# A change to a kernel

A Trainium2 kernel in Tile. Each change is traced through the code before it is run; then its result is given, and at the end why.

## The inputs

From the reference program:

~~~python
D_MODEL = 1024
BATCH = 1
SEQ = 256
DEPTH = 2
GRID_W = 64
CTX_LEN = 256
HEAD_DIM = 64
A_HEADS = 8
A_KV_HEADS = 2
B_HEADS = 8
NB_KH_MAX = 8
NB_KW = 16
C_HEADS = 16
C_KV_HEADS = 2
C_WINDOW = 128
Q_BLOCK = 128
D_FF = 2816
CONV_W = 3
ROPE_THETA = 10000.0
LN_EPS = 1e-5
RMS_EPS = 1e-6
NEG = -1e30
DN_ALPHA = (2 * DEPTH) ** 0.25
DN_BETA = (8 * DEPTH) ** -0.25
N_EVEN = (DEPTH + 1) // 2
N_ODD = DEPTH // 2
A_Q = A_HEADS * HEAD_DIM
A_KV = A_KV_HEADS * HEAD_DIM
B_W = B_HEADS * HEAD_DIM
EVEN_IN = A_Q + 2 * A_KV + 3 * B_W
EVEN_MIX = A_Q + B_W
C_Q = C_HEADS * HEAD_DIM
C_KV = C_KV_HEADS * HEAD_DIM
ODD_IN = C_Q + 2 * C_KV
ODD_MIX = C_Q
CHUNK = 64
EPS = 1e-6
MLA_HEADS = 6
MLA_Q_RANK = 256
MLA_KV_RANK = 128
MLA_NOPE = 64
MLA_ROPE = 32
MLA_V = 64
DIFF_HEADS = 6
DIFF_QK = 32
DIFF_V = 2 * DIFF_QK
CH_HEADS = 4
CH_HD = 64
CH_LEFT = 8
CH_BAND = (CH_LEFT + 1) * CHUNK
REL_MAX = 256
N_REL = REL_MAX + CHUNK
MLA_WIDTH = MLA_HEADS * MLA_V
DIFF_WIDTH = DIFF_HEADS * DIFF_V
def setup_inputs(seed=0):
    out = dict(first_inputs(seed))
    for name, value in second_inputs(seed + 1).items():
        if name != "x":
            out[name + "_2"] = value
    return out
def setup_inputs(seed=0):
    import zlib
    import numpy as np
    out = dict(_drawn_inputs(seed))
    spreads = {}
    factors = {'ev_q_gain': 8.0,
     'ev_k_gain': 8.0,
     'ev_rpb': 8.0,
     'od_sink': 8.0,
     'ffn_conv_b': 6.391,
     'attn_norm_2': 4.201,
     'mla_q_norm_2': 8.0,
     'mla_kv_norm_2': 6.359,
     'diff_norm_2': 32.078,
     'mla_out_norm_2': 23.999,
     'chunk_out_norm_2': 26.579,
     'ffn_norm_2': 7.429,
     'ffn_conv_b_2': 6.984,
     'final_norm_2': 26.992}
    for name, (base, spread) in spreads.items():
        noise = np.random.default_rng([zlib.crc32(name.encode()), seed]).standard_normal(out[name].shape)
        drawn = base * np.exp(spread * noise) if base else spread * noise
        out[name] = __import__('jax').numpy.asarray(drawn.astype(out[name].dtype))
    for name, factor in factors.items():
        out[name] = (out[name] * factor).astype(out[name].dtype)
    return out
~~~

## The kernel

This version passes the check below. Parts that the changes do not touch are left out, as marked.

~~~python
import math
from contextlib import ExitStack
import numpy as np
import concourse.bass as bass
import concourse.tile as tile
from concourse import mybir
from concourse._compat import with_exitstack
F32 = mybir.dt.float32
F32R = mybir.dt.float32r
I32 = mybir.dt.int32
AF = mybir.ActivationFunctionType
ALU = mybir.AluOpType
AX = mybir.AxisListType
P = 128
DM = 1024
# ... lines 16 to 20 left out
def host_constants():
    t = np.arange(256)
    row, col = (t // 64).astype(np.float32), (t % 64).astype(np.float32)
    half = 32
    inv = (np.float32(10000.0) ** (-np.arange(0, half, 2, dtype=np.float32) / np.float32(half))).astype(np.float32)
# ... lines 26 to 53 left out
def kernel_body(ctx: ExitStack, tc: tile.TileContext, I, out, dbg=None):
# ... lines 55 to 58 left out
    stat = ctx.enter_context(tc.tile_pool(name="stat", bufs=1))
    ring = ctx.enter_context(tc.tile_pool(name="ring", bufs=1))
# ... lines 61 to 68 left out
    def work_phase(**bufs):
        if work_pool[0] is not None:
# ... lines 71 to 85 left out
    def sm(shape, dt=F32, r=None):
        return wtile(r if r in nwork else "s", shape, dt)
    def at(shape, dt=F32R):
        return stream.tile([P] + list(shape), dt, tag="a", bufs=8, name=nm("a"))
    def xt():
        return stream.tile([P, DM], F32, tag="x", bufs=4, name=nm("x"))
    def st(n, use, bufs=2):
        return stat.tile([P, n], F32, tag=use, bufs=bufs, name=nm(use))
    BANKS = dict(acc=4, t=3, o=1)
    def pt(tag="t"):
        tag = "acc" if tag == "s" else tag
        return psum.tile([P, 512], F32, tag=tag, bufs=BANKS[tag], name=nm("ps_" + tag))
    first = ExitStack()
    const1 = first.enter_context(tc.tile_pool(name="const1", bufs=1))
    work_phase(b=5, kb=4, vb=2, pd=2, bb=2, bh=2, xr=2, s=7)
# ... lines 101 to 114 left out
    def TT(o, a, b, op, e=None):
        (e or nc.vector).tensor_tensor(o, a, b, op=op)
# ... lines 117 to 122 left out
    def araw(shape):
        return const1.tile([P] + shape, F32, tag="wa", bufs=2, name=nm("wa"))
    def wload(src, r0, nr, c0, w, own=None):
        nload[0] += 1
        since[0] += 1
        def new(c, dt):
            if own and c != "r":
                return wtile(own, [nr, w], dt)
            if since[0] >= 10 and since[0] % 5 == 0 and "uh" in nwork:
                return wtile("u" + c, [nr, w], dt)
            return ring.tile([P, nr, w], dt, tag="w" + c, bufs=RING[c], name=nm("w" + c))
        raw, hi, lo = new("r", F32), new("h", F32R), new("l", F32R)
        last_load[0] = nc.sync.dma_start(raw, src[r0:r0 + P * nr, c0:c0 + w].rearrange("(k p) f -> p k f", p=P))
        nc.scalar.copy(hi, raw)
        pool = on_pool.pop(0) if on_pool else nload[0] % share[0] == 0
        TT(lo, raw, f(hi), ALU.subtract, nc.gpsimd if pool else None)
        return hi, lo
    class ActT:
# ... lines 141 to 143 left out
        def hi(self, kc, sl=slice(None)):
            return self.tiles[kc // self.npk][:, kc % self.npk, 0, sl]
        def lo(self, kc, sl=slice(None)):
            return self.tiles[kc // self.npk][:, kc % self.npk, 1, sl]
    def tok(t):
        return slice(t * P, (t + 1) * P)
    def prod_tok(act, nkc, src, c0, w, toks, use, own=None):
        per = max(1, min(nkc, 1024 // w))
        while nkc % per:
            per -= 1
        toks = list(toks)
        steps = list(range(0, nkc, per))
        wts = {}
        for t0 in range(0, len(toks), 2):
            ps = {t: pt("acc") for t in toks[t0:t0 + 2]}
            for k0 in steps:
                if t0 == 0:
                    wts[k0] = wload(src, k0 * P, per, c0, w, own if k0 in steps[-2:] else None)
                if k0 in steps[:-2]:
                    prod_part(act, nkc, ps, k0, per, *wts[k0], w)
            for t in ps:
                for k0 in steps[-2:]:
                    prod_part(act, nkc, {t: ps[t]}, k0, per, *wts[k0], w)
                use(t, ps[t])
# ... lines 168 to 204 left out
    nc.scalar.activation(cth, ps[:, 0:16], AF.Tanh, scale=0.5)
# ... lines 206 to 209 left out
    def cols(dst, rows, n):
        r = sm([128], r="tb" if "tb" in nwork else "ad")
# ... lines 212 to 226 left out
    def ada_load(l, n, tags=("wa", "wa")):
        raws = []
        for q, tag in enumerate(tags):
            raw = araw([4, 256]) if tag == "wa" else wtile(tag, [4, 256], F32)
            nc.sync.dma_start(raw, I["ada_w"][l, q * 512:q * 512 + 512, n * 256:n * 256 + 256]
                              .rearrange("(k p) f -> p k f", p=P))
            raws.append(raw)
        return raws
    def ada_chunk(l, n, bank="acc", bank2="t", raws=None):
        raws = raws or ada_load(l, n)
        kind, quarter = n // 4, n % 4
        gi = 2 * l + (0 if kind == 2 else 1) if kind in (2, 5) else 0
        sh = 32 - 2 * gi
        p_ = pt(bank)
        for q in range(2):
            for j in range(4):
                nc.tensor.matmul(p_[32 * j:32 * j + 32, 0:256], cTw[:, 4 * q + j, sh:sh + 32], raws[q][:, j, :],
                                 start=(q == 0), stop=(q == 1))
        if kind in (2, 5):
            g = gates[:, quarter * 256:quarter * 256 + 256]
            TT(g, p_[:, 0:256], g, ALU.add)
            if quarter == 3:
                gate_rows(l, kind // 3)
            return
        a = sm([256], r="ad")
        nc.scalar.copy(a, p_[:, 0:256])
        pending.append(lambda: ada_columns(l, kind, quarter, a, bank2))
    pending = []
    def ada_columns(l, kind, quarter, a, bank2):
        p2 = pt(bank2)
# ... lines 257 to 268 left out
    def settle(n=None):
        for _ in range(len(pending) if n is None else n):
            pending.pop(0)()
# ... lines 272 to 284 left out
    GB = c1([3, 2, 8, 2], F32, "GB")
    def make_gb(idx, lnrow, l, ks, kb):
# ... lines 287 to 291 left out
        TT(GB[:, idx, 0], s1, gb, ALU.mult)
        TT(GB[:, idx, 1], s1, bb, ALU.mult)
        TT(GB[:, idx, 1], GB[:, idx, 1], sh, ALU.add)
    def actT_piece(dst, pairs, affine, t0, k2, bank="t"):
        sl = slice(t0, t0 + 256)
        p_ = pt(bank)
# ... lines 298 to 302 left out
        if affine(0)[1] is None:
# ... lines 304 to 309 left out
        tf = sm([2, 256], r="tf")
        m, a = affine(2 * k2)
        nc.scalar.activation(tf[:, 0], pv[:, 0], AF.Identity, bias=a, scale=m)
        m, a = affine(2 * k2 + 1)
        nc.vector.tensor_scalar(tf[:, 1], pv[:, 1], m, a, op0=ALU.mult, op1=ALU.add)
        def split():
            if dst.npk == 2:
                nc.scalar.copy(dst.tiles[k2][:, :, 0, :], tf)
                TT(dst.tiles[k2][:, :, 1, :], tf, f(dst.tiles[k2][:, :, 0, :]), ALU.subtract)
            else:
                for kk in range(2):
                    kc = 2 * k2 + kk
                    nc.scalar.copy(dst.hi(kc, sl), tf[:, kk])
                    TT(dst.lo(kc, sl), tf[:, kk], f(dst.hi(kc, sl)), ALU.subtract)
        return split
    def to_actT(dst, pairs, affine, t0=0, bank="t"):
        split = None
        with ordered(DVE, ACT):
            for k2 in range(4):
                nxt = actT_piece(dst, pairs, affine, t0, k2, bank)
                if split:
                    split()
                split = nxt
            split()
    xT = ActT(8, 512)
    W = I["ev_w_in"][0]
    acc0 = {t: pt("acc") for t in (2, 3, 0, 1)}
    xin = [xt() for _ in range(4)]
    rooms = [("wa", "wa"), ("kb", "kb"), ("kb", "kb"), ("b", "b"), ("b", "b"), ("vb", "vb"), ("wa", "wa"), ("kb", "kb")]
    raws, wq = {}, {}
    def load(what, quarter):
        cq = slice(quarter * 256, quarter * 256 + 256)
        if what == "a":
            for kind in range(2):
                raws[quarter, kind] = ada_load(0, 4 * kind + quarter, rooms.pop(0))
        elif what == "x":
            for t, x in enumerate(xin):
                nc.sync.dma_start(x[:, cq], (I["x"] if t < 2 else I["ctx"])[0, (t % 2) * P:(t % 2 + 1) * P, cq])
        else:
            wq[quarter] = wload(W, quarter * 256, 2, 0, 384)
    for quarter, loads in enumerate(('a0 x0 w0', 'a1 x1 w1', 'a2 x2 a3 w2', 'x3 w3')):
        for ld in loads.split():
            load(ld[0], int(ld[1]))
        for kind in range(2):
            ada_chunk(0, 4 * kind + quarter, "o", raws=raws[quarter, kind])
            settle()
        for w in range(2):
            actT_piece(xT, xin[2 * w:2 * w + 2],
                       lambda kc: (mcol[:, 0, 1, kc, w:w + 1], mcol[:, 0, 0, kc, w:w + 1]), 256 * w, quarter)()
        prod_part(xT, 8, acc0, 2 * quarter, 2, *wq[quarter], 384)
    lncol = c1([64], F32, "lncol")
    cols(lncol, [r128(I["ln_g"], "l s (k p) -> (l s k) p"), r128(I["ln_b"], "l s (k p) -> (l s k) p")], 64)
    lngc = lncol[:, 0:32].rearrange("p (a k) -> p a k", k=8)
    lnbc = lncol[:, 32:64].rearrange("p (a k) -> p a k", k=8)
    gates = c1([DM], F32, "gates")
    nc.gpsimd.memset(gates, 0.0)
    for l in range(2):
        for gi, kind in enumerate((2, 5)):
            r = 2 * (2 * l + gi)
            nc.sync.dma_start(
                gates[r:r + 2, :], I["ada_b"][l:l + 1, kind * DM:(kind + 1) * DM].to_broadcast([2, DM]))
    fillers = [(0, n) for n in range(8, 24)] + [(1, n) for n in range(24)]
    def filler(n=1, bank="acc", bank2="t"):
        for _ in range(n):
            if fillers:
                n_ = len(pending)
                ada_chunk(*fillers.pop(0), bank, bank2)
                settle(n_)
    maskB = c1([256], F32, "maskB")
    nc.sync.dma_start(maskB, I["k_once"][:, 0:256])
    maskW = c1([2, 256], F32R, "maskW")
    cm = ct([384], F32R, "cm")
    for dst, o, w in ((maskW.rearrange("p b k -> p (b k)"), 256, 512), (cm, 768, 384)):
        r_ = sm([w])
        nc.sync.dma_start(r_, I["k_once"][:, o:o + w])
        nc.scalar.copy(dst, r_)
    perm64_r = c1([P], F32R, "perm64_r")
    nc.scalar.copy(perm64_r, perm64)
    def stack_split(stage, src, nh, scale, hi_first):
        o = 0 if hi_first else 64
        hi, lo = stage[:, :, o:o + 64], stage[:, :, 64 - o:128 - o]
        nc.scalar.mul(hi, src, scale)
        STT(lo, src, scale, f(hi), ALU.mult, ALU.subtract)
    def k_split(nh, src, scale):
        d, lo = sm([nh, 128], F32R, r="ks"), sm([nh * 64], F32R, r="ks")
        nc.scalar.mul(d.rearrange("p h (a d) -> p h a d", a=2), src.unsqueeze(2).to_broadcast([P, nh, 2, 64]), scale)
        STT(lo.rearrange("p (h d) -> p h d", d=64), src, scale, f(d[:, :, 0:64]), ALU.mult, ALU.subtract)
        return d, lo
    def k_transposed(src, nh, kk_dst, klo_dst, scale=1.0):
        d, lo = k_split(nh, src, scale)
        p_ = pt()
        for i in range(nh):
            tr_r(p_[:, i * P:(i + 1) * P], d[:, i, :])
        pv = p_.rearrange("p (h q) -> p h q", q=P)
        for dst, a, b in kk_dst:
            ev(dst, pv[:, a:b, :])
        p_ = pt()
        for i in range(nh // 2):
            tr_r(p_[:, i * P:(i + 1) * P], lo[:, i * P:(i + 1) * P])
        ev(klo_dst, p_[:, 0:nh // 2 * P].rearrange("p (h q) -> p h q", q=P))
    def transposes(pd, nk, heads_n):
        nkb = nk // P
        res = []
        per = 4 // nkb
        for h0 in range(0, heads_n, per):
            hs = list(range(h0, min(heads_n, h0 + per)))
            p_ = pt()
            for i, h in enumerate(hs):
                for kb in range(nkb):
                    o = (i * nkb + kb) * P
                    tr(p_[:, o:o + P], pd[:, h, kb * P:(kb + 1) * P])
# ... lines 421 to 423 left out
            for i, h in enumerate(hs):
                res.append(d[:, i * nkb * P:(i + 1) * nkb * P].rearrange("p (k q) -> p k q", k=nkb))
# ... lines 426 to 441 left out
    class HeadsT:
        def __init__(self, nt, halves):
            self.tiles = {(t, hf): new() for t in range(nt) for hf, new in enumerate(halves)}
        def half(self, t, hf):
            return self.tiles[t, hf].rearrange("p (k a t) -> p k a t", k=4, a=2)
        def hi(self, kc, sl):
            return self.half(sl.start // P, kc // 4)[:, kc % 4, 0, :]
        def lo(self, kc, sl):
            return self.half(sl.start // P, kc // 4)[:, kc % 4, 1, :]
# ... lines 451 to 465 left out
    def rope(dst, src, nh, t, alloc):
        c = cosT[:, t, :].unsqueeze(1).to_broadcast([P, nh, 64])
        tmp = alloc([nh, 64], r="nr")
        sv = src.rearrange("p h (a b i) -> p h a b i", a=2, b=2)
        tv = tmp.rearrange("p h (a b i) -> p h a b i", a=2, b=2)
# ... lines 471 to 475 left out
        TT(dst, dst, tmp, ALU.add)
# ... lines 477 to 489 left out
        rs = st(nh, "nr_rs", 3)
# ... lines 491 to 500 left out
    def q_stage(t, qn, heads_):
        n = len(heads_)
        sq_ = wtile("pd", [n, 128], F32R)
# ... lines 504 to 523 left out
    filler()
    prod_tok(xT, 8, W, 384, 384, (2, 3, 0, 1), use_a1)
    filler()
    yT = HeadsT(4, [lambda: stream.tile([P, DM], F32R, tag="x", bufs=4, name=nm("y")), lambda: at([DM])])
    def attn_l0(qb, pairs, score, v_of, dst):
# ... lines 529 to 533 left out
        for i0 in range(0, n, per):
            hs_ = [h for pr in pairs[i0:i0 + per] for h in pr]
            nh = len(hs_)
            pd = wtile("pd", [nh, nk], F32)
# ... lines 538 to 540 left out
            for i, h in enumerate(hs_):
                score(h, view(i), slice(k0, k0 + nk))
# ... lines 543 to 545 left out
            for i in range(nh):
                j = (i % 2) * per + i // 2
                o = 2 * i0 + i
                nc.scalar.activation(pd[:, i, :], view(i), AF.Exp, bias=nmx[:, j:j + 1], accum_out=rsum[:, o:o + 1])
            pts = transposes(pd, nk, nh)
# ... lines 551 to 553 left out
        rs = st(2 * n, "a_rs")
        nc.vector.reciprocal(rs, rsum)
        o_norm(ops, n, rs, dst)
    def project_b(g):
        qk = []
        for kind in range(2):
            wts = [wload(W, k * 512, 4, 768 + 512 * kind + 256 * g, 256) for k in range(2)]
            for pr in range(2):
                p_ = pt("acc")
                for kc in range(8):
                    hi, lo = (w[:, kc % 4, pr * P:(pr + 1) * P] for w in wts[kc // 4])
                    nc.tensor.matmul(p_, hi, xT.hi(kc), start=(kc == 0), stop=False)
                    nc.tensor.matmul(p_, hi, xT.lo(kc), start=False, stop=False)
                    nc.tensor.matmul(p_, lo, xT.hi(kc), start=False, stop=(kc == 7))
# ... lines 568 to 571 left out
                qk.append(d)
        v = wtile("vb", [4, 256], F32)
        prod_tok(xT, 8, W, 1792 + 256 * g, 256, (2, 3, 0, 1), lambda t, p_: ev(v[:, t, :], p_[:, 0:256]))
# ... lines 575 to 588 left out
    def attend_a(qb):
# ... lines 590 to 593 left out
        attn_l0(qb, [(0, 1), (2, 3), (4, 5), (6, 7)], score,
                lambda h, kb: vA[:, kb, (h // 4) * 64:(h // 4) * 64 + 64], yT.half(qb, 0))
    def attend_b(qb, g, qs, ks_, v):
        bias = {pr: load_bias(g, qb, pr) for pr in range(2)} if qb < 2 else None
        def score(h, o, ks):
# ... lines 599 to 602 left out
            nc.tensor.matmul(o, q[:, 1, :], k[:, 0, :], start=False, stop=bias is None)
            if bias:
                nc.tensor.matmul(o[:, 0:256], perm64_r, bias[pr][:, 0, h % 2, :], start=False, stop=False)
                nc.tensor.matmul(o[:, 0:256], perm64_r, bias[pr][:, 1, h % 2, :], start=False, stop=True)
        attn_l0(qb, [(0, 1), (2, 3)], score, lambda h, kb: v[:, kb, h * 64:h * 64 + 64],
                yT.half(qb, 1)[:, 2 * g:2 * g + 2])
    b0 = project_b(0)
    filler(1)
    for qb in (2, 3, 0, 1):
        attend_a(qb)
        filler(1)
    b1 = project_b(1)
    filler(1)
    for qb in (2, 3, 0, 1):
        attend_b(qb, 0, *b0)
        filler(1)
    for qb in (2, 3, 0, 1):
        attend_b(qb, 1, *b1)
        filler(1)
    make_gb(0, 0, 0, 3, 2)
    def bcrow(a, tag="b", scale=None):
        g = wtile(tag, [DM], F32)
        nc.sync.dma_start(g, a.to_broadcast([P, DM]))
        if scale:
            nc.scalar.mul(g, g, scale)
        return g
    def ln_token(halves, xres, gate):
        tt = bt([DM])
        stats = stat.tile([P, 2, 6], F32, tag="bn", bufs=4, name=nm("bn"))
        for hh in range(2):
            sl = slice(hh * 512, hh * 512 + 512)
            TT(tt[:, sl], halves[hh], gate[:, sl], ALU.mult)
            STT(tt[:, sl], xres[:, sl], ALPHA, tt[:, sl], ALU.mult, ALU.add)
            nc.vector.bn_stats(stats[:, hh, :], tt[:, sl])
        mv = st(2, "ln_mv")
        nc.vector.bn_aggr(mv, stats)
        ve = st(1, "ln_ve")
        nc.vector.tensor_scalar(ve, mv[:, 1:2], 1e-5, None, op0=ALU.add)
        rs = st(1, "ln_rs")
        rsqrt(rs, ve)
        nmr = st(1, "ln_nmr")
        STT(nmr, mv[:, 0:1], -1.0, rs, ALU.mult, ALU.mult)
        nc.scalar.activation(tt, tt, AF.Identity, bias=nmr, scale=rs)
        return tt
    def ln_res(xh, lg, lb, e=None, o=None):
        r = xt() if o is None else o
# ... lines 649 to 655 left out
        wr = r128(I[cw][l], "j (k p) -> (j k) p")
        cols(taps[:, li, 0:128], [wr[0:128, :]], 128)
        cols(taps[:, li, 128:176], [wr[128:132, :], r128(I[cb][l:l + 1], "o (k p) -> (o k) p")], 48)
    def ffn_up(li, T, act, wup, s, causal, mid=None):
# ... lines 660 to 663 left out
        def open_half(nme, base):
            wt = [wload(wup, k * 512, 4, base + s * 256, 256) for k in range(2)]
            return wt, [pt()[:, 0:T], pt("t" if nme == "a" else "o")[:, 0:T]]
        def products(wt, bk, fb, sg):
            sl = slice(sg * 256, sg * 256 + 256)
# ... lines 669 to 682 left out
        for nme, base in halves:
            wt, bk = opened[nme] if mid else open_half(nme, base)
            acc = [sm([512], r="ac") for _ in range(2)] if T == 512 else [sm([512], r="ac")]
            accs[nme] = acc
            for fb in range(2):
# ... lines 688 to 691 left out
                a_ = acc[fb] if T == 512 else acc[0][:, fb * 256:fb * 256 + 256]
                c, offs = (2, ((1, 1), (0, 2))) if causal else (1, ((0, 1), (2, -1)))
                nc.scalar.activation(a_, bk[fb], AF.Identity, bias=w[3], scale=w[c])
# ... lines 695 to 701 left out
        for a, g in zip(accs["a"], accs["g"]):
            th = sm([512], r="ac")
            nc.scalar.activation(th, g, AF.Tanh, scale=0.5)
# ... lines 705 to 709 left out
            for k in range(npk):
                res.append(lambda part, t, h=h, k=k: h[:, part, k * T + t * P:k * T + (t + 1) * P])
        return res
    def ffn(li, T, act, wup, wdn, causal, mid=None, before_last=None, last=None, hook=None):
        if T == 256:
            ngroup = max(2, nwork.get("wd", 0) // 2)
            acc = {(t, h): pt("acc") for t in range(2) for h in range(2)}
            hs = {}
            def load_down(ff):
                return wload(wdn, ff * P, 1, 0, 1024, "wd" if ff >= 22 - nwork.get("wd", 0) // 2 else None)
            def down_mm(t, hf, ff, hi, lo, first=True, second=True):
                h, sl, o = hs[ff], slice(hf * 512, hf * 512 + 512), acc[t, hf]
# ... lines 722 to 737 left out
                                down_mm(t, hf, ff, *wt[ff])
                        for hfs in ((0, 1),) if t == 0 else ((0,), (1,)):
                            for part in range(2):
                                for hf in hfs:
                                    for ff in ffs[-2:]:
                                        down_mm(t, hf, ff, *wt[ff], part == 0, part == 1)
            for s in range(11):
                hs[2 * s], hs[2 * s + 1] = ffn_up(li, T, act, wup, s, causal)
                if s == 2 and hook:
                    hook()
                if s > 1:
                    down(2 * s - 4)
                    down(2 * s - 3)
            for ff in range(18, 22 - ngroup):
                down(ff)
            down_last(range(22 - ngroup, 22))
            return acc
        parts = [(0, 6), (6, 12), (12, 18), (18, 22)]
        hs = {}
        ysb = []
        def down_part(ip):
            f0, f1 = parts[ip]
            for hf in range(2):
                sl = slice(hf * 512, hf * 512 + 512)
                acc = [pt("acc") for _ in range(4)]
                for f2 in range(f0, f1, 2):
                    hi, lo = wload(wdn, f2 * P, 2, hf * 512, 512)
                    for t in range(4):
                        for k in range(2):
                            h = hs[f2 + k]
                            nc.tensor.matmul(acc[t], h(0, t), hi[:, k, :], start=(f2 + k == f0), stop=False)
                            nc.tensor.matmul(acc[t], h(0, t), lo[:, k, :], start=False, stop=False)
                            nc.tensor.matmul(acc[t], h(1, t), hi[:, k, :], start=False, stop=(f2 + k == f1 - 1))
                for t in range(4):
                    if ip == 0:
                        ev(ysb[t][:, sl], acc[t])
                    else:
# ... lines 775 to 781 stand in the diff
                    for ff in range(f0, f1):
                        hi, lo = wts[hf, f0 + (ff - f0) // 2 * 2]
                        k, h = (ff - f0) % 2, hs[ff]
                        nc.tensor.matmul(o, h(0, t), hi[:, k, :], start=(ff == f0), stop=False)
                        nc.tensor.matmul(o, h(0, t), lo[:, k, :], start=False, stop=False)
                        nc.tensor.matmul(o, h(1, t), hi[:, k, :], start=False, stop=(ff == f1 - 1))
                use(pair, acc)
        for ip, (f0, f1) in enumerate(parts):
            for s in range(f0 // 2, f1 // 2):
                hs[2 * s], hs[2 * s + 1] = ffn_up(li, T, act, wup, s, causal, mid if s == 0 else None)
                if s == 0:
                    ysb.extend(bt([DM]) for _ in range(4))
                else:
                    filler(2 if s in (1, 4) else 1, "acc", "acc")
            if ip == len(parts) - 1:
                down_last(lambda pair, acc: last(ysb, pair, acc))
                break
            down_part(ip)
            for f0_ in range(f0, f1):
                hs.pop(f0_)
            if ip == len(parts) - 2:
                make_gb(1, 1, 1, 1, 0)
                before_last(ysb)
    g2 = [bcast_gate(0, 0, w, "kb") for w in range(2)]
    def x_half(t, hf):
        x = wtile("xr", [512], F32)
        src = I["x"] if t < 2 else I["ctx"]
        nc.sync.dma_start(x, src[0, (t % 2) * P:(t % 2 + 1) * P, hf * 512:hf * 512 + 512])
        return x
    Wo = I["ev_w_out"][0]
    tts = [bt([DM]) for _ in range(4)]
    bns = [stat.tile([P, 2, 6], F32, tag="bn", bufs=4, name=nm("bn")) for _ in range(4)]
    def ln_half(tt, bn, src, hf, gate, x, scaled=None):
        sl = slice(hf * 512, hf * 512 + 512)
        TT(tt[:, sl], src, gate[:, sl], ALU.mult)
        if scaled:
            TT(tt[:, sl], tt[:, sl], x, ALU.add, scaled)
        else:
            STT(tt[:, sl], x, ALPHA, tt[:, sl], ALU.mult, ALU.add)
        nc.vector.bn_stats(bn[:, hf, :], tt[:, sl])
    def ln_stats(bn):
        mv = st(2, "ln_mv")
        nc.vector.bn_aggr(mv, bn)
        ve = st(1, "ln_ve")
        nc.vector.tensor_scalar(ve, mv[:, 1:2], 1e-5, None, op0=ALU.add)
# ... lines 827 to 839 stand in the diff
    for hf in range(2):
        prod_tok(yT, 8, Wo, hf * 512, 512, (2, 3, 0, 1),
                 lambda t, p_: ln_half(tts[t], bns[t], p_, hf, g2[t // 2], x_half(t, hf)))
    for w in (1, 0):
        with ordered(DVE):
            for t in (2 * w, 2 * w + 1):
                ln_finish(tts[t], bns[t])
        if w:
            to_actT(xT, tts[2:4], lambda kc: (GB[:, 0, 0, kc, 1:2], GB[:, 0, 1, kc, 1:2]), t0=256)
    share[0] = 4
    def latents():
        to_actT(x2in, tts[0:2], lambda kc: (GB[:, 0, 0, kc, 0:1], GB[:, 0, 1, kc, 0:1]), bank="acc")
        lg, lb = bcrow(I["ln_g"][0, 0:1, :], "kb"), bcrow(I["ln_b"][0, 0:1, :], "kb")
        for t in (2, 3, 0, 1):
            x1[t] = ln_res(tts[t], lg, lb)
        work_phase(ur=1, uh=1, ul=1, b=14, s=8)
        g5.extend(bcast_gate(0, 1, w) for w in range(2))
    g5 = []
    if "x1" in dbg:
        for t in range(4):
            nc.sync.dma_start(dbg["x1"][t], x1[t])
    x2in = xT
    xT = ActT(8, 512)
    x2 = []
    bns = [stat.tile([P, 2, 6], F32, tag="bn", bufs=4, name=nm("bn")) for _ in range(4)]
    def residual(ysb):
        for t in (2, 3, 0, 1):
            nc.gpsimd.tensor_tensor(ysb[t], ysb[t], g5[t // 2], op=ALU.mult)
            STT(ysb[t], x1[t], ALPHA, ysb[t], ALU.mult, ALU.add)
    def norm_pair(ysb, pair, acc):
# ... lines 870 to 875 stand in the diff
                    sl = slice(hf * 512, hf * 512 + 512)
                    tmp = sm([512], r="tf")
# ... lines 878 to 888 stand in the diff
            nc.sync.dma_start(dbg["x2"][t], x2[t])
    work_phase(wo=4, b=7, kp=2, pd=2, sq="pd", nr=3, pt=2, on=2, tf="on", ks=2, ad=1, ln="b", s="on")
    late = ctx.enter_context(tc.tile_pool(name="late", bufs=1, side="right"))
    def cl(shape, dt=F32, name="c"):
        return ct(shape, dt, name, late)
    W = I["od_w_in"][0]
    vv = sm([4, 128], r="kp")
    kk1 = bt([2, 512], F32R)
    klo1 = sm([512], F32R, r="kp")
    def use_kv(t, p_):
        e1 = sm([2, 64], r="nr")
        nc.scalar.copy(e1, p_[:, 0:128].rearrange("p (h d) -> p h d", d=64))
        ev(vv[:, t, :], p_[:, 128:256])
        if t < 2:
            r = sm([2, 64], r="nr")
            rope(r, e1, 2, t, sm)
            e1 = r
        k_transposed(e1, 2, [(kk1[:, :, tok(t)], 0, 2)], klo1[:, tok(t)].unsqueeze(1))
    sinkb = c1([16], F32, "sinkb")
    nc.sync.dma_start(sinkb, I["od_sink"].to_broadcast([P, 16]))
    yT = HeadsT(2, [lambda: at([DM])] * 2)
    qg = []
    def project_q(g):
        qs = [bt([4, 256], F32R) for _ in range(2)]
        qg.append(qs)
        def use(t, p_):
            e1 = sm([8, 64], r="nr")
            nc.scalar.copy(e1, p_.rearrange("p (h d) -> p h d", d=64))
            r = sm([8, 64], r="nr")
            rope(r, e1, 8, t, sm)
            sq_ = bt([8, 128], F32R, r="sq")
            stack_split(sq_, r, 8, 0.125, g == 0)
            for h0 in (0, 4):
                p2 = pt()
                for i in range(4):
                    tr_r(p2[:, i * P:(i + 1) * P], sq_[:, h0 + i, :])
                ev(qs[h0 // 4][:, :, tok(t)], p2.rearrange("p (h q) -> p h q", h=4))
# ... lines 926 to 931 stand in the diff
    filler(1)
    for g in range(2):
        qs = qg[g]
        hs = 64 * g
        for qb in range(2):
            ops = pt("o")
            rsum = st(8, "c_sum")
            for ip in range(4):
                pd = bt([2, 512], r="pd")
                nmx = st(2, "c_nmx", 4)
                mx = st(2, "c_mx", 4)
                views = [pt("s") for _ in range(2)]
                for s in range(2):
                    h = 2 * ip + s
                    q = qs[h // 4][:, h % 4, tok(qb)]
                    nc.tensor.matmul(views[s], q, kk1[:, g, :], start=True, stop=False)
                    nc.tensor.matmul(views[s], q[hs:hs + 64], klo1[hs:hs + 64, :], start=False, stop=False)
                    nc.tensor.matmul(views[s][:, 0:256], ident_r, maskW[:, qb, :], start=False, stop=True)
                    nc.vector.tensor_reduce(mx[:, s:s + 1], views[s], axis=AX.X, op=ALU.max)
                sk = sinkb[:, g * 8 + 2 * ip:g * 8 + 2 * ip + 2]
                TT(mx, mx, sk, ALU.max)
                nc.vector.tensor_scalar(nmx, mx, -1.0, None, op0=ALU.mult)
                for s in range(2):
                    nc.scalar.activation(pd[:, s, :], views[s], AF.Exp, bias=nmx[:, s:s + 1],
                                         accum_out=rsum[:, 2 * ip + s:2 * ip + s + 1])
                es = st(2, "c_es", 3)
                TT(es, sk, nmx, ALU.add)
                nc.scalar.activation(es, es, AF.Exp)
                TT(rsum[:, 2 * ip:2 * ip + 2], rsum[:, 2 * ip:2 * ip + 2], es, ALU.add)
                pts = transposes(pd, 512, 2)
                pv_pair(ops, ip * P, pts, lambda s, kb: vv[:, kb, g * 64:g * 64 + 64])
                if len(fillers) > 3:
                    filler(1)
            rs = st(8, "c_rs")
            nc.vector.reciprocal(rs, rsum)
            o_norm(ops, 4, rs, yT.half(qb, g))
    g2 = bcast_gate(1, 0, 0)
    make_gb(2, 2, 1, 3, 2)
    tts = [bt([DM], r="ln") for _ in range(2)]
    bns = [stat.tile([P, 2, 6], F32, tag="bn", bufs=4, name=nm("bn")) for _ in range(2)]
    for hf in range(2):
        prod_tok(yT, 8, I["od_w_out"][0], hf * 512, 512, range(2),
                 lambda t, p_: ln_half(tts[t], bns[t], p_, hf, g2, x2[t][:, hf * 512:hf * 512 + 512],
                                       nc.vector if hf else nc.gpsimd), "wo" if hf else None)
    lg, lb = bcrow(I["ln_g"][1, 0:1, :], scale=ALPHA), bcrow(I["ln_b"][1, 0:1, :], scale=ALPHA)
    xT = ActT(8, 256)
    x1 = []
    filler(2, 'o')
    with ordered(DVE, POOL):
        for t in range(2):
            done = ln_finish(tts[t], bns[t])
        x1.extend(ln_res(tts[t], lg, lb) for t in range(2))
    to_actT(xT, tts, lambda kc: (GB[:, 2, 0, kc, 0:1], GB[:, 2, 1, kc, 0:1]))
    filler(1, 'o')
    b2 = cl([54], F32, "b2")
    rc = cl([2, 32], F32, "rc")
    rsn = cl([2, 32], F32, "rsn")
    dbias_t = late.tile([P, 6, 384], F32, name="dbias", tag="dbias")
    dbias = [dbias_t[:, h, :] for h in range(6)]
    nlam = cl([2], F32, "nlam")
    LI = [0.8 - 0.6 * math.exp(-0.3 * l) for l in range(2)]
    GB2 = cl([2, 8], F32, "GB2")
    def tables():
        R = lambda n, pat: r128(I[n], pat)
        cols(b2, [R("attn_norm_2", "l (k p) -> (l k) p"), R("ffn_norm_2", "l (k p) -> (l k) p"),
                  R("mla_q_norm_2", "l (k p) -> (l k) p"), R("mla_kv_norm_2", "l (k p) -> (l k) p"),
                  R("mla_out_norm_2", "l (k p) -> (l k) p"), R("diff_norm_2", "l (k p) -> (l k) p"),
                  R("chunk_out_norm_2", "l (k p) -> (l k) p")], 54)
        posi = sm([256], I32, r="tb")
        nc.sync.dma_start(posi, I["positions_2"].to_broadcast([P, 256]))
        posf = sm([256], r="tb")
        nc.vector.tensor_copy(posf, posi)
        pci = late.tile([P, 2], I32, tag="pci", name="pci")
        nc.sync.dma_start(pci, I["positions_2"].rearrange("o (b p) -> p (o b)", p=P), allow_slow_non_contiguous=True)
        pcf = st(2, "pcf", 1)
        nc.vector.tensor_copy(pcf, pci)
        ang, kq = sm([2, 16], r="tb"), sm([2, 16], r="tb")
        for b in range(2):
            nc.vector.tensor_scalar(ang[:, b, :], invf, pcf[:, b:b + 1], None, op0=ALU.mult)
        MAGIC = 12582912.0
        nc.vector.tensor_scalar(kq, ang, float(np.float32(1.0 / (2 * math.pi))), MAGIC, op0=ALU.mult, op1=ALU.add)
        nc.vector.tensor_scalar(kq, kq, MAGIC, None, op0=ALU.subtract)
        c1 = 6.28125
        c2 = float(np.float32(2 * math.pi - c1).view(np.uint32) & np.uint32(0xFFFFF000)) if False else 0.0019350051879882812
        c3 = float(np.float32(2 * math.pi - c1 - c2))
        for c_ in (c1, c2, c3):
            STT(ang, kq, -c_, ang, ALU.mult, ALU.add)
        lim = float(np.nextafter(np.float32(math.pi), np.float32(0)))
        nc.vector.tensor_scalar(ang, ang, lim, -lim, op0=ALU.min, op1=ALU.max)
        nc.scalar.activation(rsn[:, :, 16:32], ang, AF.Sin)
        nc.vector.tensor_scalar(rsn[:, :, 0:16], rsn[:, :, 16:32], -1.0, None, op0=ALU.mult)
        STT(ang, ang, -1.0, ang, ALU.mult, ALU.max)
        nc.vector.tensor_scalar(ang, ang, -1.0, math.pi / 2, op0=ALU.mult, op1=ALU.add)
# ... lines 1025 to 1027 left out
        dist = sm([384], r="tb")
# ... lines 1029 to 1034 left out
        lam4 = sm([2, 4, 32], r="tb")
        nc.sync.dma_start(lam4, I["diff_lambda_2"].rearrange("l a d -> (l a d)").unsqueeze(0).to_broadcast([P, 256])
                            .rearrange("p (l a d) -> p l a d", l=2, a=4))
        lp = sm([2, 2, 32], r="tb")
# ... lines 1039 to 1046 left out
        g5.append(bcast_gate(1, 1, 0, "g5"))
        TT(GB2[:, 0], lngc[:, 3, :], b2[:, 0:8], ALU.mult)
        TT(GB2[:, 1], lnbc[:, 3, :], b2[:, 0:8], ALU.mult)
    work_phase(b=5, tb=3, wd=8, g5=1, lg="b", ln="b", s=7)
    g5 = []
    acc = ffn(1, 256, xT, I["ffn_w_up"][1], I["ffn_w_down"][1], False, hook=tables)
    xhat = [bt([DM], r="ln") for _ in range(2)]
    bns = [stat.tile([P, 2, 6], F32, tag="bn", bufs=4, name=nm("bn")) for _ in range(2)]
    lg, lb = bcrow(I["ln_g"][1, 1:2, :], "lg"), bcrow(I["ln_b"][1, 1:2, :], "lg")
    with ordered(DVE, POOL):
        def half(t, hf):
            ln_half(xhat[t], bns[t], acc[t, hf], hf, g5[0], x1[t][:, hf * 512:hf * 512 + 512],
                    nc.vector)
        half(0, 0)
        half(0, 1)
        st0 = ln_stats(bns[0])
        half(1, 0)
        ln_apply(xhat[0], *st0)
        half(1, 1)
        ln_finish(xhat[1], bns[1])
        x = [ln_res(xhat[0], lg, lb)]
    xT = ActT(8, 256)
    to_actT(xT, xhat, lambda kc: (GB2[:, 0, kc:kc + 1], GB2[:, 1, kc:kc + 1]))
    x.append(ln_res(xhat[1], lg, lb))
# ... lines 1071 to 1076 left out
    W3A = dict(b=11, cb="b", kp=3, kr=1, vd=2, qf="pd", sq="pd", ln="pd", jk="pd", pd=4, pa=3, c="pa", pt=3, tf="pt", on=2, ks=3, s="pa", m="pd")
# ... lines 1078 to 1087 left out
        rs = st(n, "rms_rs", 3)
# ... lines 1089 to 1091 left out
        rs = rms_stat([x_], DM)
        o = bt([DM], r="ln")
        nc.vector.tensor_scalar(o, x_, rs, None, op0=ALU.mult)
# ... lines 1095 to 1097 left out
    for l in range(2):
        W = I["w_in_2"][l]
        if l:
            work_phase(**W3A)
            xT = ActT(8, 256)
            to_actT(xT, x, lambda kc: (b2[:, l * 8 + kc:l * 8 + kc + 1], None))
        rx, rxd, rx8 = [], [], []
        for t in range(2):
            rx.append(rms_stat([x[t]], DM))
            rxd.append(st(1, "rxd"))
            nc.vector.tensor_scalar(rxd[t], rx[t], SD, None, op0=ALU.mult)
            rx8.append(st(1, "rx8"))
# ... lines 1110 to 1113 left out
        def use_m(t, p_):
# ... lines 1115 to 1128 left out
            tmp = st(32, "m_kr")
            TT(tmp[:, 0:16], kr[:, 16:32], rsn[:, t, 0:16], ALU.mult)
            TT(tmp[:, 16:32], kr[:, 0:16], rsn[:, t, 16:32], ALU.mult)
            TT(krope[:, t, :], kr, rc[:, t, :], ALU.mult)
            TT(krope[:, t, :], krope[:, t, :], tmp, ALU.add)
            cqn.append(c_)
        on_pool.extend([1, 0, 1, 0] if l == 0 else [])
        share[0] = 2
        prod_tok(xT, 8, W, 0, 416, range(2), use_m)
        qd, kd = [], []
        for which, dst in ((0, qd), (1, kd)):
# ... lines 1140 to 1156 left out
            prod_tok(xT, 8, W, 416 + 384 * which, 384, range(2), use_d)
        for k in range(3):
# ... lines 1159 to 1162 left out
            tf = sm([256], r="tf")
            nc.vector.tensor_scalar(tf, p_[:, 0:256], g, None, op0=ALU.mult)
            nc.scalar.copy(cT.hi(k), tf)
            TT(cT.lo(k), tf, f(cT.hi(k)), ALU.subtract)
        cqT = cT
        class Shift:
            T, npk = 256, 2
            def hi(self, kc, sl=slice(None)):
                return cqT.hi(2, sl)
            def lo(self, kc, sl=slice(None)):
# ... lines 1173 to 1176 left out
        for half in range(2):
            prod_tok(cT, 2, I["mla_w_uq_2"][l], half * 288, 288, range(2),
                     lambda t, p_: nc.scalar.activation(
                         qf[t][:, 3 * half:3 * half + 3, :],
                         p_[:, 0:288].rearrange("p (h d) -> p h d", d=96), AF.Copy, scale=SM))
        for half in range(2):
            def use_kv2(t, p_):
                pv_ = p_[:, 0:384].rearrange("p (h d) -> p h d", d=128)
                nc.scalar.copy(kf[t][:, 3 * half:3 * half + 3, 0:64], pv_[:, :, 0:64])
                nc.vector.tensor_copy(vm[:, t, 192 * half:192 * half + 192].rearrange("p (h d) -> p h d", d=64),
                                      pv_[:, :, 64:128])
            prod_tok(Shift(), 1, I["mla_w_ukv_2"][l], half * 384, 384, range(2), use_kv2)
        for t in range(2):
            tmp = sm([6, 32], r="tf")
            qr = qf[t][:, :, 64:96]
            TT(tmp[:, :, 0:16], qr[:, :, 16:32], rsn[:, t, 0:16].unsqueeze(1).to_broadcast([P, 6, 16]), ALU.mult)
            TT(tmp[:, :, 16:32], qr[:, :, 0:16], rsn[:, t, 16:32].unsqueeze(1).to_broadcast([P, 6, 16]), ALU.mult)
            TT(qr, qr, rc[:, t, :].unsqueeze(1).to_broadcast([P, 6, 32]), ALU.mult)
            TT(qr, qr, tmp, ALU.add)
            nc.vector.tensor_copy(kf[t][:, :, 64:96], krope[:, t, :].unsqueeze(1).to_broadcast([P, 6, 32]))
        qm, km = [], []
        for srcs, dst in ((qf, qm), (kf, km)):
            for hp in range(3):
# ... lines 1200 to 1207 left out
                dst.append(d)
        vd = mt([2, 384], r="vd")
        prod_tok(xT, 8, W, 1184, 384, range(2), lambda t, p_: nc.scalar.mul(vd[:, t, :], p_[:, 0:384], rx[t]))
# ... lines 1211 to 1233 left out
        def project_c():
            prod_tok(xT, 8, W, 1568, 512, range(2), use_c)
            prod_tok(xT, 8, W, 2080, 256, range(2), lambda t, p_: nc.scalar.mul(vc[:, t, :], p_[:, 0:256], rx[t]))
        ytok = [xt() for _ in range(2)]
        def attend_mc(qb, kind, npair, per):
# ... lines 1239 to 1242 left out
                for i0 in range(0, npair, per):
# ... lines 1244 to 1246 left out
                    pd = sm([2, nk], r="pa") if nh == 2 else bt([nh, nk], r="pd")
                    place = (lambda i: (0, i)) if per == 1 else (lambda i: (i % 2, i // 2))
                    for i in range(nh):
# ... lines 1250 to 1253 left out
                        if kind == "m":
                            qo, ko = s * 256 + qb * P, slice(s * 256, s * 256 + 256)
# ... lines 1256 to 1269 left out
                    for i in range(nh):
                        b, s = place(i)
                        o = 2 * i0 + i
                        nc.scalar.activation(pd[:, i, :], banks[b][:, s * 256:s * 256 + nk], AF.Exp,
                                             bias=nmx[:, 2 * b + s:2 * b + s + 1], accum_out=rsum[:, o:o + 1])
                    pts = transposes(pd, nk, nh)
# ... lines 1276 to 1286 left out
        def attend_diff(qb):
# ... lines 1288 to 1290 left out
            for hp in range(3):
                pd = bt([4, 256], r="pd")[:, :, 0:nk]
# ... lines 1293 to 1296 left out
                for s in range(2):
# ... lines 1298 to 1311 left out
                    for m in range(2):
                        nc.scalar.activation(pd[:, 2 * s + m, :], b_[:, m * 256:m * 256 + nk], AF.Exp,
                                             bias=nmx[:, 2 * s + m:2 * s + m + 1],
# ... lines 1315 to 1322 left out
                p4 = pd.rearrange("p (s m) k -> p s m k", m=2)
# ... lines 1324 to 1360 left out
        to_actT(yT, ytok, ygain)
        share[0] = 4
        xa = [xt() for _ in range(2)]
        for hf in range(2):
            sl = slice(hf * 512, hf * 512 + 512)
            prod_tok(yT, 8, I["w_out_2"][l], hf * 512, 512, range(2),
                     lambda t, p_: TT(xa[t][:, sl], p_, x[t][:, sl], ALU.add), "b" if hf else None)
        xT = ActT(8, 256)
        xn = [rms_tok(xa[t]) for t in range(2)]
        to_actT(xT, xn, lambda kc: (b2[:, 16 + l * 8 + kc:17 + l * 8 + kc], None))
# ... lines 1371 to 1374 left out
        acc = ffn(2 + l, 256, xT, I["w_ffn_in_2"][l], I["w_ffn_out_2"][l], True)
        x = [xt() for _ in range(2)]
        if l:
            break
        for t in range(2):
            for hf in range(2):
                sl = slice(hf * 512, hf * 512 + 512)
                TT(x[t][:, sl], acc[t, hf], xa[t][:, sl], ALU.add)
    xg = [bt([DM], r="ln") for _ in range(2)]
    ss = [st(2, "f_ss") for _ in range(2)]
    rs = [st(1, "f_rs") for _ in range(2)]
    def half_norm(t, hf):
        sl = slice(hf * 512, hf * 512 + 512)
        TT(x[t][:, sl], acc[t, hf], xa[t][:, sl], ALU.add)
        nc.scalar.activation(sm([512], r="ac"), x[t][:, sl], AF.Square, accum_out=ss[t][:, hf:hf + 1])
# ... lines 1390 to 1399 left out
        for hf in range(2):
# ... lines 1401 to 1423 left out
def build(nc, arrays, dbg=None):
    I = {n: nc.dram_tensor(f"in_{n}", a.shape, mybir.dt.from_np(a.dtype), kind="ExternalInput").ap()
# ... lines 1426 to 1438 left out
~~~

## The check

Each version is built for the chip and then run in the instruction-level simulator with its race detector on. The run must end, and the outputs must be finite and agree with the reference within bounds. A version can fail by a data race, a semaphore race, a deadlock, NaN or inf, wrong values, a read of memory that it has not written, or a refusal by the build. The simulator fills memory that was never written with NaN and refuses most reads of bytes that still belong to an earlier tile. Tile gives a tile its slot at its first write; tiles of one tag take their slots in the order in which the code first writes them, while other ready work may be reordered; a deadlock over slots is found when the kernel is built.

## Change 1, to the kernel above

~~~diff
--- before.py
+++ after.py
@@ -775,7 +775,8 @@
                         TT(ysb[t][:, sl], acc[t], ysb[t][:, sl], ALU.add)
         def down_last(use):
             f0, f1 = parts[-1]
-            wts = {(hf, f2): wload(wdn, f2 * P, 2, hf * 512, 512) for hf in range(2) for f2 in range(f0, f1, 2)}
+            own = ["b", "b", "b", None]
+            wts = {(hf, f2): wload(wdn, f2 * P, 2, hf * 512, 512, own.pop(0)) for hf in range(2) for f2 in range(f0, f1, 2)}
             for pair in ((0, 1), (2, 3)):
                 acc = {(t, hf): pt("acc") for t in pair for hf in range(2)}
                 for (t, hf), o in acc.items():
@@ -827,13 +828,14 @@
         rs = st(1, "ln_rs")
         rsqrt(rs, ve)
         return mv, rs
-    def ln_apply(tt, mv, rs):
+    def ln_apply(tt, mv, rs, o=None):
+        o = tt if o is None else o
         nmr = st(1, "ln_nmr")
         STT(nmr, mv[:, 0:1], -1.0, rs, ALU.mult, ALU.mult)
-        nc.scalar.activation(tt[:, 0:512], tt[:, 0:512], AF.Identity, bias=nmr, scale=rs)
-        return nc.vector.tensor_scalar(tt[:, 512:1024], tt[:, 512:1024], rs, nmr, op0=ALU.mult, op1=ALU.add)
-    def ln_finish(tt, bn):
-        return ln_apply(tt, *ln_stats(bn))
+        nc.scalar.activation(o[:, 0:512], tt[:, 0:512], AF.Identity, bias=nmr, scale=rs)
+        return nc.vector.tensor_scalar(o[:, 512:1024], tt[:, 512:1024], rs, nmr, op0=ALU.mult, op1=ALU.add)
+    def ln_finish(tt, bn, o=None):
+        return ln_apply(tt, *ln_stats(bn), o)
     xT = ActT(8, 512)
     x1 = {}
     share[0] = 2
@@ -870,6 +872,7 @@
         w = pair[0] // 2
         if w == 0:
             lg, lb = bcrow(I["ln_g"][0, 1:2, :], scale=ALPHA), bcrow(I["ln_b"][0, 1:2, :], scale=ALPHA)
+        out_ = {t: xt() for t in pair} if w else {}
         with ordered(DVE, POOL):
             for t in pair:
                 for hf in range(2):
@@ -878,11 +881,14 @@
                     TT(tmp, acc[t, hf], g5[w][:, sl], ALU.mult)
                     TT(ysb[t][:, sl], ysb[t][:, sl], tmp, ALU.add)
                     nc.vector.bn_stats(bns[t][:, hf, :], ysb[t][:, sl])
-                ln_finish(ysb[t], bns[t])
+                ln_finish(ysb[t], bns[t], out_.get(t))
             if w == 0:
                 x2.extend(ln_res(ysb[t], lg, lb) for t in pair)
-        to_actT(xT, [ysb[t] for t in pair],
-                lambda kc: (GB[:, 1, 0, kc, w:w + 1], GB[:, 1, 1, kc, w:w + 1]), t0=256 * w)
+        later.append(lambda: to_actT(xT, [out_.get(t, ysb[t]) for t in pair],
+                                     lambda kc: (GB[:, 1, 0, kc, w:w + 1], GB[:, 1, 1, kc, w:w + 1]), t0=256 * w))
+        if w == 0:
+            later.pop()()
+    later = []
     ffn(0, 512, x2in, I["ffn_w_up"][0], I["ffn_w_down"][0], False, latents, residual, norm_pair)
     if "x2" in dbg:
         for t in range(2):
@@ -926,6 +932,7 @@
         prod_tok(xT, 8, W, g * 512, 512, range(2), use)
     project_q(0)
     filler(1)
+    later.pop()()
     project_q(1)
     filler(1)
     prod_tok(xT, 8, W, 1024, 256, (0, 1, 2, 3), use_kv)
~~~

### Trace

1. The hunks, in the diff's order.
 - Hunk 1, `down_last` (512-token `ffn` only): a list `own` is popped into `wload`. Of the four last down-projection loads, three put `hi` and `lo` in work tag "b".
 - Hunk 2, `ln_apply`/`ln_finish`: optional output `o`, defaulting to in place.
 - Hunk 3, `norm_pair`: `out_`, two "x" tiles for the pair with `w` = 1.
 - Hunk 4, `norm_pair`: normalizes into `out_`. `to_actT` becomes a closure in `later`, run at once for `w` = 0 and kept for `w` = 1. `later = []` precedes `ffn(...)`.
 - Hunk 5: `later.pop()()` between `project_q(0)` with its filler and `project_q(1)`.

2. Hunk 1, arguments. `wload(src, r0, nr, c0, w, own=None)` receives `wdn, f2 * P, 2, hf * 512, 512, own.pop(0)`, so the sixth value is `own`. The comprehension has hf 0, 1 and f2 18, 20, so four pops from four entries: (0,18) "b", (0,20) "b", (1,18) "b", (1,20) None. Inside, `if own and c != "r": return wtile(own, [nr, w], dt)` makes a [P, 2, 512] F32R tile, 4096 bytes per partition, the size of `bt([DM])`. Size and dtype are fine. Each "b" load makes two tiles, `hi` and `lo`, so six "b" tiles in all.

3. Are there six free slots in "b"? The phase is `work_phase(ur=1, uh=1, ul=1, b=14, s=8)`, opened inside `latents`, so 14 slots. The holders at `down_last` are counted one by one.
 - `ysb.extend(bt([DM]) for _ in range(4))`: 4 tiles, written in `down_part(0)`, read in `norm_pair`. All four are live.
 - `g5.extend(bcast_gate(0, 1, w) for w in range(2))`: 2 tiles, made after the phase opens. The body of `bcast_gate` is left out. Other calls give it tags such as "kb" and "g5", names that belong to `work_phase`. In this phase the names are ur, uh, ul, b, s; a full-row [DM] gate without a tag fits "b", the default that `bcrow` has too. Both are live, since `TT(tmp, acc[t, hf], g5[w][:, sl], ALU.mult)` reads them in `norm_pair`.
 - The hidden activations `hs`: the allocation line is left out, but the reader is `h[:, part, k * T + t * P:...]`, two parts over 512 tokens, 4096 bytes per ff block. For T = 512 `accs` has two entries per s, so there is one h tile per ff.

4. Could h live elsewhere than in "b"? Stream tag "a" has `bufs=8`, and x2in, an ActT(8, 512), needs 8 × 2 × 512 × 4 = 32 KiB, all eight 4 KiB slots, while `ffn_up` still reads it. Tag "x" has four slots, held by x1 until `residual`. Tag "s" has 8 slots and also serves four `ac` tiles per s plus `th`; six live h tiles would not fit there. That leaves "b". As a check on the passing code: 4 ysb + 2 g5 + 6 h of a part + 2 h of the next s is 14, exactly `b=14`. The count agrees with the constant.

5. The count at `down_last`. The last part is (18, 22), so 4 h tiles, ff 18..21, written by s = 9 and 10. Those of part (12, 18) are released after `down_part(2)`. Before the change: 4 + 2 + 4 = 10, with `lg` and `lb` of `norm_pair` bringing 12. After it: 10 + 6 = 16 before `lg` and `lb`, against 14.
 - Load (0,18): hi, lo take slots 11 and 12.
 - Load (0,20): hi, lo take slots 13 and 14.
 - Load (1,18): hi needs a fifteenth, lo a sixteenth.

6. Can one of the fourteen be released before load (1,18) is written? Each is tested.
 - The h tiles: `for pair in ((0, 1), (2, 3))` and `for (t, hf), o in acc.items()` read ff 18..21 for every t and hf. The second accumulator, t = 0, hf = 1, already reads `wts[1, 18]`, and the later ones read h again. Release lies after the load.
 - The weights (0,18) and (0,20): read for hf = 0 by t = 0, 1 and again by t = 2, 3. The t = 1 product follows t = 0, hf = 1 in code order. Might the scheduler move the hf = 0 products ahead? Pair (2, 3) needs "acc" banks: BANKS has `acc=4`, and pair (0, 1) takes all four. Bank (0, 1) is released only after `norm_pair` reads it, and it is filled with products of `wts[1, 18]`. At most the banks of hf = 0 for t = 0, 1 could go early, giving two banks to (2,0) and (2,1), taken in writing order.

7. That last point needs care, since reordering could break the wait. Suppose (0,0) and (1,0) complete. Their banks are released by `TT(tmp, acc[t, hf], ...)` in `norm_pair`, which stands under `with ordered(DVE, POOL)` with t outer and hf inner. The DVE order is therefore (0,0), (0,1), (1,0), (1,1). Reading (0,1) needs `wts[1, 18]`, and (1,0) is behind it, so only bank (0,0) could be freed. And (3,0), the last reader of `wts[0, *]`, is the third accumulator of the second pair and gets no bank. So the weights in slots 11 to 14 stay.

8. ysb and g5. ysb[0] is read through the normalization and `to_actT`, after (0,1). ysb[2] and ysb[3] wait for pair (2, 3). g5[0] is read with acc[1, 1], g5[1] with pair (2, 3). All lie behind load (1,18). So load (1,18) waits for a slot whose release waits for products of load (1,18). Tile allocates at first write and finds such a cycle when the kernel is built.

9. Hunk 2. With `o` None, `o = tt`, as before. With a tile, ACT writes columns 0 to 511 and DVE 512 to 1023 of an F32 [P, 1024] SBUF tile from another. Both are legal, and all columns are written. Closed.

10. Hunk 3, "x" slots. Four are held by x1, read last in `residual`, which runs before `down_last`. x2[0], x2[1], out_[2], out_[3] then take four. The next "x" writes are the `ln_res` tiles after `od_w_out`, behind the deferred read of out_. Closed.

11. Hunks 4 and 5. `pair`, `w`, `out_` and `ysb` belong to one `norm_pair` call, so the closure keeps w = 1. `xT` is next rebound after `od_w_out`, later than the pop, so the 512-column tile is meant. `project_q(0)` reads `range(2)`, columns 0 to 255; `use_kv` reads (0, 1, 2, 3) after the pop. The old phase is closed by then, but `out_.get(t, ysb[t])` gives stream tiles, so no dead "b" tile is read. `tf` falls to "on", the tag the later `to_actT` of that phase already uses with the same shape. GB index 1 is not rewritten between. Closed.

12. Weighing. The deferral holds. The fault is the slot demand of hunk 1: 16 "b" tiles that must coexist against 14, on every schedule. It rests on h and g5 standing in "b", which the 14 of the passing phase bears out although their allocation lines are left out. If g5 stood elsewhere, 14 would just fit and `lg`, `lb` could wait for the weights. The forecast is a slot deadlock found at the build.

Verdict before the run: it deadlocks (chance of passing: 12 in 100).

### Result

The version deadlocked.

~~~text
DeadlockException: Deadlock detected!
Tile wa1330_7668 (needed by I-7669, InstDMACopy from kernel.py::231) is waiting for a slot of tag 'wa' of pool 'const1' (bufs=2); all of that tag's slots are held by wa1290_7480, wa1291_7482.
Tile b1203_7084 (needed by I-7087, InstTensorCopy from kernel.py::136) is waiting for a slot of tag 'b' of pool 'work797' (bufs=14); all of that tag's slots are held by b1157_6772, b1159_6779, b1184_7036, b1186_7043, b1197_7072, b1198_7073, b1200_7078, b1201_7079, b798_3603, b799_3605, b808_3733, b809_3734, b810_3735, b811_3736.
Tile wr1309_7568 (needed by I-7571, InstDMACopy from kernel.py::135) is waiting for a slot of tag 'wr' of pool 'ring' (bufs=3); all of that tag's slots are held by wr1202_7083, wr1275_7404, wr1306_7550.
Tile wh1276_7405 (needed by I-7408, InstTensorCopy from kernel.py::136) is waiting for a slot of tag 'wh' of pool 'ring' (bufs=4); all of that tag's slots are held by wh1206_7090, wh1267_7363, wh1270_7381, wh1273_7399.
If the tiles on a line above must be live at the same time, raise bufs= for their tag or give some of them another tag.
  line 1443, in kernel: build(nc, arrays)
  line 1436, in build: with tile.TileContext(nc, schedule_with_timeline_sim=True) as tc:
~~~

## Trying a fix

Steps 5 to 8 found this. `b1203_7084` is `hi` of load (1,18); the fourteen holders are ysb, g5, four h tiles, and `hi`/`lo` of (0,18) and (0,20). One load in "b" leaves two slots for `lg` and `lb`.

~~~diff
--- before.py
+++ after.py
@@ -776,5 +776,5 @@
         def down_last(use):
             f0, f1 = parts[-1]
-            own = ["b", "b", "b", None]
+            own = ["b", None, None, None]
             wts = {(hf, f2): wload(wdn, f2 * P, 2, hf * 512, 512, own.pop(0)) for hf in range(2) for f2 in range(f0, f1, 2)}
             for pair in ((0, 1), (2, 3)):
~~~

The peak in "b" becomes 4 ysb + 2 g5 + 4 h + 2 weights = 12, and `lg` and `lb` make exactly 14, so none of them waits for a later product. The loads (0,20) and (1,18) return to the places they had in the passing version, and no space is added. The remaining risk is a second fault, hidden so far, in the deferred `to_actT` or the "x" slots of `out_`; steps 10 and 11 count against it. Chance of passing: 87 in 100.

The patched version passed the check.

The build found slots for every tile and the outputs agreed, though the patched version was not run on a chip. This cures the fault and keeps the deferral, but gives up the "b" slots of loads (0,20) and (1,18). That `g5` and the hidden blocks stand in "b" is inferred from left-out lines. Raising `b=14` would be another place to mend, at a cost in SBUF; it was not tried.

## Why change 1 failed

Tiles of one tag that must live together may not outnumber its `bufs`, when the release of each waits for the tile that has no slot. The rule comes from the trace's slot counts. The message confirms the count, fourteen slots held and a fifteenth wanted; that their releases wait for load (1,18) follows from the code. Before the change no weights of `down_last` stood in "b": `wload` put them in the ring, where the message gives "wh" four slots, or in the "u" tags for a load that meets `since[0] >= 10 and since[0] % 5 == 0`.

On a chip. The build stops while the instructions are being ordered, so no program exists and nothing reaches a chip.

The trace in hindsight. The forecast of a deadlock was right, and steps 5 to 8 decided it. The stop came at the fifteenth tile, as they said.

One bound is loose: step 6 says that at most the two hf 0 banks go early, "giving two banks to (2,0) and (2,1)". Under the DVE order (0,0), (0,1), (1,0), (1,1), only bank (0,0) can be freed, as step 7 then shows.

Steps 3 and 4 placed `g5` and the hidden blocks in "b" by inference from left-out lines and the sum 14. The message's fourteen holders, by number and order of creation, fit both. Steps 9 to 11 cleared the output argument, the "x" slots and the deferral by code. The first build stopped before a run could test them; the patched version keeps all three and passed, which bears those steps out for the check, though no run tested one of these hunks alone.

To carry over. When loads are moved to another tag, count every tile of that tag that must be live until the last of those loads is used, including weights kept for a second pass whose accumulators wait for banks of the first, and compare the sum with `bufs`.
